# A change to a kernel

A Trainium2 kernel in Tile for eight cores. Each change is traced through the code before it is run; then its result is given, and at the end why.

## The inputs

From the reference program:

~~~python
D_MODEL = 2048
BATCH = 1
SEQ = 256
DEPTH = 1
PLE_DIM = 256
SC_WIDTH = D_MODEL // 2
SC_KERNEL = 3
CF_WIDTH = D_MODEL // 2
CF_KERNEL = 31
GLA_HEADS = 4
GLA_KEY_DIM = D_MODEL // 2
GLA_VAL_DIM = D_MODEL
GLA_DK = GLA_KEY_DIM // GLA_HEADS
GLA_DV = GLA_VAL_DIM // GLA_HEADS
GLA_GATE_RANK = 16
GLA_GATE_NORMALIZER = 16.0
GLA_CHUNK = 64
D_FF = -(-8 * D_MODEL // (3 * 256)) * 256
EPS = 1e-6
IN_SPLITS = (SC_WIDTH, SC_WIDTH, SC_WIDTH,
             CF_WIDTH, CF_WIDTH,
             GLA_KEY_DIM, GLA_KEY_DIM, GLA_VAL_DIM,
             GLA_VAL_DIM, GLA_GATE_RANK,
             D_MODEL, D_MODEL, D_MODEL)
IN_COLS = sum(IN_SPLITS)
kernel_name = "hybrid_conv_conformer_gla_trunk"
_drawn_inputs = setup_float32
def setup_float32(seed: int = 0) -> dict:
    key = jax.random.key(0)
    ks = jax.random.split(key, 24)
    nrm = lambda k, shape, scale: jax.random.normal(k, shape, jnp.float32) * scale
    gain = lambda k, shape: 1.0 + 0.05 * jax.random.normal(k, shape, jnp.float32)
    L = DEPTH
    return {
        "x": nrm(ks[0], (BATCH, SEQ, D_MODEL), 1.0),
        "p": nrm(ks[1], (DEPTH, BATCH, SEQ, PLE_DIM), 1.0),
        "g_mix": gain(ks[2], (L, D_MODEL)),
        "w_in": nrm(ks[3], (L, D_MODEL, IN_COLS), D_MODEL ** -0.5),
        "sc_conv_w": nrm(ks[4], (L, SC_KERNEL, SC_WIDTH), SC_KERNEL ** -0.5),
        "sc_conv_b": nrm(ks[5], (L, SC_WIDTH), 0.01),
        "w_sc_out": nrm(ks[6], (L, SC_WIDTH, D_MODEL), SC_WIDTH ** -0.5),
        "cf_conv_w": nrm(ks[7], (L, CF_KERNEL, CF_WIDTH), CF_KERNEL ** -0.5),
        "cf_conv_b": nrm(ks[8], (L, CF_WIDTH), 0.01),
        "cf_ln_g": gain(ks[9], (L, CF_WIDTH)),
        "cf_ln_b": nrm(ks[10], (L, CF_WIDTH), 0.01),
        "w_cf_out": nrm(ks[11], (L, CF_WIDTH, D_MODEL), CF_WIDTH ** -0.5),
        "w_gla_gk": nrm(ks[12], (L, GLA_GATE_RANK, GLA_KEY_DIM), GLA_GATE_RANK ** -0.5),
        "b_gla_gk": nrm(ks[13], (L, GLA_KEY_DIM), 0.01),
        "g_gla_norm": gain(ks[14], (L, GLA_DV)),
        "w_gla_out": nrm(ks[15], (L, GLA_VAL_DIM, D_MODEL), GLA_VAL_DIM ** -0.5),
        "w_o": nrm(ks[16], (L, D_MODEL, D_MODEL), D_MODEL ** -0.5),
        "g_ffn": gain(ks[17], (L, D_MODEL)),
        "w_gate_up": nrm(ks[18], (L, D_MODEL, 2 * D_FF), D_MODEL ** -0.5),
        "w_down": nrm(ks[19], (L, D_FF, D_MODEL), D_FF ** -0.5),
        "g_ple": gain(ks[20], (L, D_MODEL)),
        "w_ple_gate": nrm(ks[21], (L, D_MODEL, D_MODEL), D_MODEL ** -0.5),
        "w_ple": nrm(ks[22], (L, PLE_DIM, D_MODEL), PLE_DIM ** -0.5),
        "g_final": gain(ks[23], (D_MODEL,)),
    }
def setup_float32(seed=0):
    import zlib
    import numpy as np
    out = dict(_drawn_inputs(seed))
    spreads = {}
    factors = {'sc_conv_b': 21.535,
     'cf_conv_b': 8.0,
     'cf_ln_g': 3.468,
     'cf_ln_b': 33.236,
     'b_gla_gk': 8.0,
     'g_gla_norm': 4.379,
     'g_ple': 30.682,
     'g_ffn': 3.052}
    for name, (base, spread) in spreads.items():
        noise = np.random.default_rng([zlib.crc32(name.encode()), seed]).standard_normal(out[name].shape)
        drawn = base * np.exp(spread * noise) if base else spread * noise
        out[name] = __import__('jax').numpy.asarray(drawn.astype(out[name].dtype))
    for name, factor in factors.items():
        out[name] = (out[name] * factor).astype(out[name].dtype)
    return out
def setup_inputs():
    return {k: jnp.asarray(v).astype(jnp.bfloat16) for k, v in setup_float32(0).items()}
~~~

## The kernel

This version passes the check below. Parts that the changes do not touch are left out, as marked.

~~~python
import numpy as np
import concourse.bass as bass
from concourse import mybir
from concourse.replica_groups import get_hbm_peer
G8 = [list(range(8))]
BF = mybir.dt.bfloat16
F32 = mybir.dt.float32
ACT = mybir.ActivationFunctionType
ALU = mybir.AluOpType
AX = mybir.AxisListType
CORES = ("core_a", "core_b", "hbm")
PAIRS = ("core_a", "core_b")
D = 2048
T = 256
P = 128
KT = D // P
EPS = 1e-6
O_SCB, O_SCC, O_SCX, O_CFA, O_CFG = 0, 1024, 2048, 3072, 4096
O_Q, O_K, O_V, O_G, O_LR = 5120, 6144, 7168, 9216, 11264
O_MA, O_MB, O_MC = 11280, 13328, 15376
SUB = 32
RD = float(D) ** -0.5
NB = T // SUB
# ... lines 24 to 45 left out
ET = mybir.EngineType
ORDER = {ET.PE, ET.DVE, ET.Activation, ET.SP}
def kernel(tc, ins, outs):
    nc = tc.nc
    out = outs[0]
    V, S, PE, GP = nc.vector, nc.scalar, nc.tensor, nc.gpsimd
    w_in = ins["w_in"]
    from contextlib import ExitStack
    with ExitStack() as st:
# ... lines 55 to 59 left out
        est = ExitStack()
        ep = est.enter_context(tc.sbuf_pool(name="early", bufs=1))
        tpool = [est.enter_context(tc.sbuf_pool(name="tmpe", bufs=8))]
        nbuf = [4, 2]
        class _TP:
            def tile(self, shape, dt, name, bufs=None):
                n_ = int(np.prod(shape[1:])) * (4 if dt == F32 else 2)
                if bufs == 1:
                    return ep.tile(shape, dt, name=name)
                tag, nb = ("f16", 8) if n_ <= 16 else ("f512", nbuf[0]) if n_ <= 512 else ("f1k", nbuf[1])
                return tpool[0].tile(shape, dt, name=name, tag=tag, bufs=nb)
        tp = _TP()
        def win_slice(off, width, k0=0, k1=KT):
            return w_in[0, k0 * P:k1 * P, bass.ds(off, width)].rearrange("(k p) c -> p k c", p=P)
        def wload(dst, src):
            nc.sync.dma_start(out=dst, in_=src)
# ... lines 76 to 79 left out
        identb = cst.tile([P, P], BF, name="identb")
        rows1 = cst.tile([KT, P], BF, name="rows1")
        wgk = cst.tile([17, 256], BF, name="wgk")
        mask0 = cst.tile([P, 2 * P], BF, name="mask0")
        ident32 = cst.tile([P, P], F32, name="ident32")
        xe = ap_.tile([P, 4 * D], BF, name="xe")
# ... lines 86 to 90 left out
        XC = [[(0, 1024), (1024, 1536), (1536, 2048)], [(0, 1024), (1024, 2048)]]
# ... lines 92 to 99 left out
        onesb = cst.tile([P, P], BF, name="onesb")
        V.memset(onesb[:], 1.0)
        pid_v = V.partition_id()
        NBK = 4
        SB = T // NBK
        KW = NBK * T
        mhalf = cst.tile([P, 4], F32, name="mhalf")
        V.memset(mhalf[:], -0.5)
        Kp = ep.tile([P, 2, KW + T], BF, name="Kp")
        rows = cst.tile([64, P], BF, name="rows")
        R_ = {}
        rload = []
        n = 0
        for nm, ap in (("cf_w", ins["cf_conv_w"][0]), ("sc_w", ins["sc_conv_w"][0]), ("sc_b", ins["sc_conv_b"][:, :]),
                       ("cf_b", ins["cf_conv_b"][:, :]),
                       ("ln_g", ins["cf_ln_g"][:, :]), ("ln_b", ins["cf_ln_b"][:, :]),
# ... lines 116 to 122 left out
        NR = n
        for n0, m, ap in rload[:6]:
            nc.gpsimd.dma_start(out=rows[n0:n0 + m, :], in_=ap)
        BIG = 12288
        def big(nm):
            return wp.tile([P, BIG], BF, name=nm, tag="big", bufs=5)
        def part(t, off, k, w):
            return t[:, off:off + k * w].rearrange("p (k c) -> p k c", c=w)
# ... lines 131 to 136 left out
        def load_win(dst, off):
            for k0 in (0, 8):
                wload(dst[:, k0:k0 + 8, :], win_slice(off, dst.shape[2], k0, k0 + 8))
# ... lines 140 to 150 left out
        x_own = ep.tile([P, 2, 256], BF, name="x_own")
        p_sb = cst.tile([P, 2, 256], BF, name="p_sb")
        gfin = cst.tile([P, 256], BF, name="gfin")
        w_ple = cst.tile([P, 2, 256], BF, name="w_ple")
        def load_k16(t, src):
            for k0 in (0, 8):
                wload(t[:, k0:k0 + 8, :], src[0, k0 * P:(k0 + 8) * P, :].rearrange("(k p) c -> p k c", p=P))
        def gate(dst, src):
            V.tensor_copy(dst, src)
        bg4 = big("bg4")
        wo, wpg = part(bg4, 0, KT, 256), part(bg4, 4096, KT, 256)
        HV = [(0, P), (P, T)]
        def vc(nm, i=0):
            return vec[:, R_[nm] + i:R_[nm] + i + 1]
        def rsqrt(dst, ms):
            return GP.tensor_tensor(dst, ms, mhalf[:, 0:ms.shape[1]], ALU.pow)
        def allgather(dst, src, pat, stream):
            with tc.collective(replica_groups=G8, shared_outs=[dst], sems=1, stream=stream) as cc:
                inc = cc.remote_dma_broadcast_einops(dst, src, remote_sem=cc.sems[0], repeat=pat)
                cc.wait_inc(cc.sems[0], inc, acquire=[dst])
                return cc.last_trigger
        def pairsend(dst, src, stream):
            with tc.collective(replica_groups=G8, shared_outs=[dst], sems=1, stream=stream) as cc:
                for arm in tc.SwitchCoreId([ET.Pool], n=128):
                    peer = get_hbm_peer(arm.pa)
                    cc.remote_dma(dst, src, remote_sem=cc.sems[0], pid=peer.peer_pid, routing_id=peer.peer_routing_id,
                                  dma_engine_mask=peer.peer_dma_mask)
                cc.wait_inc(cc.sems[0], 16, acquire=[dst])
        wps = pt.tile([P, P], F32, name="wps", tag="s0", bufs=1)
        for _ in range(40):
            PE.matmul(wps[:], lhsT=onesb[:], rhs=onesb[:], start=True, stop=True)
        gmix = cst.tile([P, KT], F32, name="gmix")
        hT = ep.tile([P, KT, T], BF, name="hT")
        ss = cst.tile([P, 2, 7], F32, name="ss")
        V.memset(ss[:], 0.0)
        V.memset(ss[:, :, 6:7], EPS)
        r0 = cst.tile([P, 2], F32, name="r0")
        dgr = ep.tile([P, 2, P], BF, name="dgr")
        CK = 31
        gbuf = ap_.tile([P, 2, 2112], BF, name="gbuf")
        gflat = gbuf[:].rearrange("p a b -> p (a b)")
        dgw = gflat[:, 0:CK * P].rearrange("p (k c) -> p k c", c=P)
        rsm = tp.tile([P, 2], F32, name="rsm", bufs=1)
        gm_ps = pt.tile([P, KT], BF, name="gm_ps", tag="t")
        PE.transpose(gm_ps[:], rows1[:], identb[:KT, :KT])
        def sq(h, q_):
            c0, c1 = XC[h][q_]
            cm, w_ = (c0 + c1) // 2, (c1 - c0) // 2
            V.scalar_tensor_tensor(gflat[:, 0:w_], x_sb[:, h, c0:cm], 1.0 / D, x_sb[:, h, c0:cm],
                                   ALU.mult, ALU.mult, accum_out=ss[:, h, q_ * 2:q_ * 2 + 1])
            S.activation(gflat[:, 1024:1024 + w_], x_sb[:, h, cm:c1], ACT.Square, scale=RD,
                         accum_out=ss[:, h, q_ * 2 + 1:q_ * 2 + 2])
        def rsum(h):
            V.tensor_reduce(rsm[:, h:h + 1], ss[:, h, :], AX.X, ALU.add)
            return rsqrt(r0[:, h:h + 1], rsm[:, h:h + 1])
        def diag(h):
            V.tensor_scalar(dgr[:, h, :], identb[:], r0[:, h:h + 1], None, ALU.mult)
        def trg(h, k0):
            tr = ps.tile([P, 4, P], F32, name="tr", tag="m")
            for j in range(4):
                PE.matmul(tr[:, j, :], lhsT=x_sb[:, h, (k0 + j) * P:(k0 + j + 1) * P], rhs=dgr[:, h, :],
                          start=True, stop=True)
            return tr
        def trv(h, k0, tr):
            if k0 % 8 == 0 or (h == 1 and k0 == 12):
                V.tensor_tensor(hT[:, k0:k0 + 4, h * P:(h + 1) * P], tr[:],
                                gmix[:, k0:k0 + 4].unsqueeze(2).to_broadcast([P, 4, P]), ALU.mult)
            else:
                for j in range(4):
                    S.activation(hT[:, k0 + j, h * P:(h + 1) * P], tr[:, j, :], ACT.Copy,
                                 scale=gmix[:, k0 + j:k0 + j + 1])
# ... lines 222 to 238 left out
        def colmm(dst, w, c0):
            for k in range(KT):
                PE.matmul(dst, lhsT=w[:, k, c0:c0 + P], rhs=hT[:, k, :], start=(k == 0), stop=(k == KT - 1))
        def colmm2(w):
            z = ps.tile([P, 2, T], F32, name="zp", tag="m")
            for t_ in range(2):
                colmm(z[:, t_, :], w, t_ * P)
            return z
        V.tensor_copy(ident32[:], identb[:])
        lrT = cst.tile([17, T], BF, name="lrT")
        V.memset(lrT[:], 1.0)
        vb = ep.tile([P, 2, 256], BF, name="vb")
        lrb = cst.tile([P, 2, 16], BF, name="lrb")
        def vmm(vp, h, k0, k1, c0=0, c1=272):
            for k in range(k0, k1):
                PE.matmul(vp[:, c0:c1], lhsT=hT[:, k, h * P:(h + 1) * P], rhs=wv[:, k, c0:c1],
                          start=(k == 0 and c0 == 0), stop=(k == KT - 1))
        vp = pt.tile([P, 272], F32, name="vp", tag="t")
        vmm(vp, 0, 0, 8, 0, 256)
# ... lines 258 to 260 left out
        vmm(vp, 0, 0, 8, 256, 272)
        V.memset(Kp[:], 0.0)
        vmm(vp, 0, 8, KT)
        S.copy(lrb[:, 0, :], vp[:, 256:272])
        S.copy(vb[:, 0, :], vp[:, 0:256])
        vp = ps.tile([P, 272], F32, name="vp", tag="m")
        vmm(vp, 1, 0, KT)
        S.copy(lrb[:, 1, :], vp[:, 256:272])
        qkp = ps.tile([P, T], F32, name="qkp", tag="m")
        qkq = ps.tile([P, T], F32, name="qkq", tag="m")
        gp = pt.tile([P, 2, T], F32, name="gp", tag="t")
        lps = pt.tile([16, T], BF, name="lps", tag="t")
        for k in range(KT):
            PE.matmul(qkp[:], lhsT=wqk[:, k, 0:P], rhs=hT[:, k, :], start=(k == 0), stop=(k == KT - 1))
            if k == 2:
                for h, (a, b) in enumerate(HV):
                    PE.transpose(lps[:, a:b], lrb[:, h, :], identb[:])
                S.copy(lrT[0:16, :], lps[:])
            if k == 8:
                for t_ in range(2):
                    PE.matmul(gp[:, t_, :], lhsT=wgk[:, t_ * P:(t_ + 1) * P], rhs=lrT[:], start=True, stop=True)
        for k in range(KT):
            PE.matmul(qkq[:], lhsT=wqk[:, k, P:2 * P], rhs=hT[:, k, :], start=(k == 0), stop=(k == KT - 1))
            if k == 7:
                v_ps = pt.tile([P, 64], BF, name="v_ps", tag="t")
                PE.transpose(v_ps[:, :NR], rows[:NR, :], identb[:NR, :NR])
                vec = cst.tile([P, 64], F32, name="vec")
        S.copy(vb[:, 1, :], vp[:, 0:256])
        qk2 = xe[:, 4096:5120].rearrange("p (a f) -> p a f", a=2)
        qkm = qk2[:, 0, :]
        F2 = [P, 2, T]
        ab = ep.tile(F2, F32, name="ab")
        mn = ep.tile(F2, F32, name="mn")
        V.tensor_scalar(mn[:], gp[:], 0.0, None, ALU.min)
        V.scalar_tensor_tensor(ab[:], mn[:], 2.0, gp[:], ALU.mult, ALU.subtract)
        S.preload_act_table_set("natural_log_exp_and_others")
        S.activation(ab[:], ab[:], ACT.Exp)
        S.activation(ab[:], ab[:], ACT.Ln, bias=1.0)
        V.tensor_copy(qkm[:, 0:T], qkp[:])
        V.tensor_copy(vec[:, :NR], v_ps[:, :NR])
        S.copy(qkm[:, T:2 * T], qkq[:])
        S.copy(wgo[0:1, 0, 0:1], qkm[0:1, T:T + 1])
        load_win(wgo, pid * 256 + O_G)
        S.preload_act_table_set("exp_and_others")
        V.tensor_tensor(mn[:], mn[:], ab[:], ALU.subtract)
        rq = qk2
        pairsend(qk2[:, 1, :], qkm, "qk")
        kz = ep.tile([P, 2, T], BF, name="kz")
        zer = ep.tile([P, T], F32, name="zer")
        with tc.issue_after(getattr(pw_i, "ins", pw_i)):
            GP.memset(zer[:], 0.0)
        bcum = ep.tile(F2, F32, name="bcum")
        for t_ in range(2):
            V.tensor_tensor_scan(bcum[:, t_, :], mn[:, t_, :], zer[:], 0.0, ALU.add, ALU.add)
        b4 = bcum[:].rearrange("p t (b s) -> p (t b) s", s=SB)
        ctr = b4[:, :, SB // 2 - 1:SB // 2]
        dd = ep.tile([P, 2 * NBK, SB], F32, name="dd")
        V.tensor_tensor(dd[:], b4, ctr.to_broadcast([P, 2 * NBK, SB]), ALU.subtract)
        V.tensor_scalar(dd[:], dd[:], 960.0, -960.0, ALU.min, ALU.max)
        bc16 = cst.tile([P, 2 * NBK], F32, name="bc16")
        V.tensor_scalar(bc16[:], ctr.rearrange("p a o -> p (a o)"), 1.0 / 16, None, ALU.mult)
        PT = 19
        for c0 in range(0, PT, 4):
            c1 = min(PT, c0 + 4)
            GP.tensor_tensor(dgw[:, c0:c1, :], identb[:].unsqueeze(1).to_broadcast([P, c1 - c0, P]),
                             vec[:, R_["cf_w"] + c0:R_["cf_w"] + c1].unsqueeze(2).to_broadcast([P, c1 - c0, P]), ALU.mult)
        def pairz(w, off, nm):
            z = colmm2(w)
            buf = xe[:, off:off + 1024].rearrange("p (a f) -> p a f", a=4)
            return z, buf
        def pairgo(z, buf, nm):
            S.copy(buf[:, 0:2, :], z[:])
            pairsend(buf[:, 2:4, :].rearrange("p a f -> p (a f)"), buf[:, 0:2, :].rearrange("p a f -> p (a f)"), nm)
        par = pid_v % 2
        cfz, cf4 = pairz(wcf, 5120, "cf")
        csig = zer
        u_pad = ep.tile([P, CK - 1 + T], BF, name="u_pad")
        V.memset(u_pad[:, 0:CK - 1], 0.0)
        en = ep.tile([P, 2, NBK, SB], BF, name="en")
        S.activation(en[:].rearrange("p t b s -> p (t b s)"), dd[:].rearrange("p b s -> p (b s)"), ACT.Exp, scale=-1.0 / 16)
        eq = ep.tile(F2, BF, name="eq")
        S.activation(eq[:].rearrange("p t s -> p (t s)"), dd[:].rearrange("p b s -> p (b s)"), ACT.Exp, scale=1.0 / 16)
        pairgo(cfz, cf4, "cf")
        S.copy(wma[0:1, 0, 0:1], cf4[0:1, 1, 0:1])
        load_win(wma, pid * 256 + O_MA)
        wload(p_sb[:], ins["p"][0, 0].rearrange("(h p) c -> p h c", p=P))
        wload(gfin[:], ins["g_final"][:].unsqueeze(0).to_broadcast([P, 256]))
        wload(w_ple[:], ins["w_ple"][0].rearrange("(k p) c -> p k c", p=P))
        scz, sc4 = pairz(wsc, 6144, "sc")
        V.tensor_copy(kz[:].rearrange("p t s -> p (t s)").unsqueeze(1), rq[:, bass.ds(1 - pid_v % 2, 1), :])
        Qp = ep.tile(F2, BF, name="Qp")
        V.scalar_tensor_tensor(Qp[:].rearrange("p t s -> p (t s)").unsqueeze(1), rq[:, bass.ds(pid_v % 2, 1), :], 0.0625,
                               eq[:].rearrange("p t s -> p (t s)").unsqueeze(1), ALU.mult, ALU.mult)
        Kd = Kp[:, :, 0:NBK * (T + SB)].rearrange("p t (b j) -> p t b j", j=T + SB)
        V.tensor_tensor(Kd[:, :, :, 0:SB], kz[:].rearrange("p t (b s) -> p t b s", s=SB), en[:], ALU.mult)
        eb = ep.tile([P, 2, NBK, T], BF, name="eb")
        for B in range(1, NBK):
            w_ = B * SB
            for t_ in range(2):
                S.activation(eb[:, t_, B, :w_], bcum[:, t_, :w_], ACT.Exp, scale=-1.0 / 16,
                             bias=bc16[:, t_ * NBK + B:t_ * NBK + B + 1])
            V.tensor_tensor(Kp[:, :, B * T:B * T + w_], kz[:, :, :w_], eb[:, :, B, :w_], ALU.mult)
        S.activation(csig[:].unsqueeze(1), cf4[:, bass.ds(2 - pid_s % 2, 1), :], ACT.Tanh, scale=0.5)
        V.tensor_scalar(csig[:], csig[:], 0.5, 0.5, ALU.mult, ALU.add)
        V.tensor_tensor(u_pad[:, CK - 1:].unsqueeze(1), cf4[:, bass.ds(3 * par, 1), :], csig[:].unsqueeze(1), ALU.mult)
        va = [ep.tile([P, T], F32, name=f"va{i}") for i in range(2)]
        vtaps = list(range(PT, CK))
        def vtap(n_):
            for _ in range(n_):
                if not vtaps:
                    return
                j = vtaps.pop(0)
                a_ = va[(j - PT) % 2]
                if j - PT == 0:
                    V.tensor_scalar(a_[:], u_pad[:, j:j + T], vc("cf_w", j), vc("cf_b"), ALU.mult, ALU.add)
                elif j - PT == 1:
                    V.tensor_scalar(a_[:], u_pad[:, j:j + T], vc("cf_w", j), None, ALU.mult)
                else:
                    V.scalar_tensor_tensor(a_[:], u_pad[:, j:j + T], vc("cf_w", j), a_[:], ALU.mult, ALU.add)
        vtap(3)
        pairgo(scz, sc4, "sc")
        S.copy(wmb[0:1, 0, 0:1], sc4[0:1, 1, 0:1])
        load_win(wmb, pid * 256 + O_MB)
        wload(wmc[:, 0:8, :], win_slice(pid * 256 + O_MC, 256, 0, 8))
        P0 = ep.tile([P, T], BF, name="P0")
        P1 = ep.tile([P, P], BF, name="P1")
        s0 = pt.tile([P, T], F32, name="s0", tag="s0", bufs=1)
        s1 = pt.tile([P, P], F32, name="s1", tag="s1", bufs=1)
        for B in range(NBK):
            for t_ in range(2):
                PE.matmul(s0[:, B * SB:(B + 1) * SB], lhsT=Kp[:, t_, B * T:B * T + P],
                          rhs=Qp[:, t_, B * SB:(B + 1) * SB], start=(t_ == 0), stop=(t_ == 1))
        HB = NBK // 2
        for B in range(HB, NBK):
            for t_ in range(2):
                PE.matmul(s1[:, (B - HB) * SB:(B - HB + 1) * SB], lhsT=Kp[:, t_, B * T + P:B * T + 2 * P],
                          rhs=Qp[:, t_, B * SB:(B + 1) * SB], start=(t_ == 0), stop=(t_ == 1))
        V.scalar_tensor_tensor(P0[:], s0[:], 1e30, mask0[:], ALU.min, ALU.mult)
        V.scalar_tensor_tensor(P1[:], s1[:], 1e30, mask0[:, 0:P], ALU.min, ALU.mult)
        vtap(12)
        V.tensor_tensor(va[0][:], va[0][:], va[1][:], ALU.add)
        cv = ps.tile([P, T], F32, name="cv", tag="m")
        for j in range(PT):
            PE.matmul(cv[:], lhsT=dgw[:, j, :], rhs=u_pad[:, j:j + T], start=(j == 0), stop=(j == PT - 1))
        oT = mn
        st6 = cst.tile([P, 6], F32, name="st6")
        sqo = ep.tile(F2, BF, name="sqo")
        op_ = ps.tile(F2, F32, name="op_", tag="m")
        for e in range(2):
            PE.matmul(op_[:, e, :], lhsT=vb[:, 0, e * P:(e + 1) * P], rhs=P0[:], start=True, stop=False)
            PE.matmul(op_[:, e, P:T], lhsT=vb[:, 1, e * P:(e + 1) * P], rhs=P1[:], start=False, stop=True)
        S.copy(oT[:], op_[:])
        S.activation(sqo[:].rearrange("p e t -> p (e t)"), op_[:].rearrange("p e t -> p (e t)"), ACT.Square)
        cacc = ep.tile([P, T], F32, name="cacc")
        cb = ep.tile(F2, BF, name="cb")
        V.tensor_tensor(cacc[:], cv[:], va[0][:], ALU.add)
        S.copy(cb[:, 0, :], cacc[:])
        V.tensor_tensor(cb[:, 1, :], cacc[:], cacc[:], ALU.mult)
        bps = ps.tile([P, T], F32, name="bps", tag="m")
        colmm(bps[:], wscb, 0)
        sp = pt.tile([P, 6], F32, name="sp", tag="t")
        for h in range(2):
            for e in range(2):
                PE.matmul(sp[:, 4 + h:5 + h], lhsT=sqo[:, e, h * P:(h + 1) * P], rhs=onesb[:, 0:1], start=(e == 0), stop=(e == 1))
        gz = ps.tile([P, 2, T], F32, name="zp", tag="m")
        for k in range(KT):
            PE.matmul(gz[:, 0, :], lhsT=wgo[:, k, 0:P], rhs=hT[:, k, :], start=(k == 0), stop=(k == KT - 1))
            if k == 8:
                for h in range(2):
                    for q_ in range(2):
                        PE.matmul(sp[:, q_ * 2 + h:q_ * 2 + h + 1], lhsT=cb[:, q_, h * P:(h + 1) * P], rhs=onesb[:, 0:1], start=True, stop=True)
                V.tensor_copy(st6[:], sp[:])
        colmm(gz[:, 1, :], wgo, P)
        stg = ap_.tile([P, 8, 6], F32, name="stg")
        allgather(stg[:], st6[:], "R p f -> S p R f", "st")
        gate(wmc[0:1, 8, 0:1], st6[0:1, 0:1])
        wload(wmc[:, 8:16, :], win_slice(pid * 256 + O_MC, 256, 8, 16))
        wload(x_own[:], ins["x"][0, :, bass.ds(pid * 256, 256)].rearrange("(h p) c -> p h c", p=P))
        wload(woc[:, 0:8, :], ins["w_sc_out"][0].rearrange("(k p) c -> p k c", p=P))
        wload(woc[:, 8:16, :], ins["w_cf_out"][0].rearrange("(k p) c -> p k c", p=P))
        load_k16(wgla, ins["w_gla_out"])
        wload(wo[:, 0:8, :], ins["w_o"][0, 0:8 * P, :].rearrange("(k p) c -> p k c", p=P))
        s_pad = ep.tile([P, 2 + T], F32, name="s_pad")
        V.memset(s_pad[:, 0:2], 0.0)
        V.tensor_tensor(s_pad[:, 2:].unsqueeze(1), sc4[:, bass.ds(3 * par, 1), :], sc4[:, bass.ds(2 - par, 1), :], ALU.mult)
        sacc = tp.tile([P, T], F32, name="sacc", bufs=1)
        V.tensor_scalar(sacc[:], s_pad[:, 0:T], vc("sc_w", 0), vc("sc_b"), ALU.mult, ALU.add)
        V.scalar_tensor_tensor(sacc[:], s_pad[:, 1:1 + T], vc("sc_w", 1), sacc[:], ALU.mult, ALU.add)
        cs4 = cst.tile([P, 4], F32, name="cs4")
        V.tensor_reduce(cs4[:], stg[:, :, 0:4].rearrange("p r f -> p f r"), AX.X, ALU.add)
        mr = cst.tile([P, 6], F32, name="mr")
        mu = mr[:, 0:2]
        V.tensor_scalar(mu, cs4[:, 0:2], 1.0 / 1024, None, ALU.mult)
        mu2 = cst.tile([P, 2], F32, name="mu2")
        V.tensor_tensor(mu2[:], mu, mu, ALU.mult)
        var = cst.tile([P, 4], F32, name="var")
        V.scalar_tensor_tensor(var[:, 0:2], cs4[:, 2:4], 1.0 / 1024, mu2[:], ALU.mult, ALU.subtract)
        go2 = cst.tile([P, 2], F32, name="go2")
        V.tensor_reduce(go2[:], stg[:, bass.ds(pid_v // 2 * 2, 2), 4:6].rearrange("p r f -> p f r"), AX.X, ALU.add)
        V.tensor_scalar(var[:, 2:4], go2[:], 1.0 / 512, None, ALU.mult)
        V.tensor_scalar(var[:], var[:], EPS, None, ALU.add)
        rsqrt(mr[:, 2:6], var[:])
        V.scalar_tensor_tensor(sacc[:], s_pad[:, 2:2 + T], vc("sc_w", 2), sacc[:], ALU.mult, ALU.add)
        msg1 = [ap_.tile([P, 4, P], BF, name=f"msg1_{h}") for h in range(2)]
        for h, (a, b) in enumerate(HV):
            V.tensor_tensor(msg1[h][:, 0, :], sacc[:, a:b], bps[:, a:b], ALU.mult)
        th = ab
        S.activation(th[:].rearrange("p e t -> p (e t)"), gz[:].rearrange("p e t -> p (e t)"), ACT.Tanh, scale=0.5)
        V.tensor_scalar(th[:], th[:], 0.5, 0.5, ALU.mult, ALU.add)
        hl = tp.tile([P, 8], BF, name="hl")
        V.tensor_copy(hl[:, 0:6], mr[:])
# ... lines 472 to 476 left out
        for e in range(2):
            V.scalar_tensor_tensor(th[:, e, :], gz[:, e, :], vc("gn", e), th[:, e, :], ALU.mult, ALU.mult)
        V.tensor_tensor(oT[:], oT[:], th[:], ALU.mult)
        sm = ap_.tile([P, 3, 2, T], BF, name="sm")
        def mgate(i, mz=None, cols=slice(0, T)):
            if mz is None:
                mz = colmm2(wm[i])
            mt = tp.tile(F2, BF, name="mt")
            S.activation(mt[:].rearrange("p e t -> p (e t)"), mz[:].rearrange("p e t -> p (e t)"), ACT.Tanh, scale=0.5)
            V.tensor_scalar(sm[:, i, :, :], mt[:], 0.5, 0.5, ALU.mult, ALU.add)
        mz0 = ps.tile(F2, F32, name="mz0", tag="m")
        colmm(mz0[:, 0, :], wm[0], 0)
        dgf = dg.rearrange("p n c -> p (n c)")
        B1 = pt.tile([P, 4 * P], F32, name="B1", tag="t")
        B2 = pt.tile([P, 2 * P], F32, name="B2", tag="t")
# ... lines 492 to 498 left out
        for h, (a, b) in enumerate(HV):
            V.tensor_tensor(cacc[:, a:b], cacc[:, a:b], B1[:, a:b], ALU.subtract)
            V.tensor_tensor(cacc[:, a:b], cacc[:, a:b], B1[:, T + a:T + b], ALU.mult)
            V.tensor_scalar(cacc[:, a:b], cacc[:, a:b], vc("ln_g"), vc("ln_b"), ALU.mult, ALU.add)
            ct = tp.tile([P, P], F32, name="ct")
            S.activation(ct[:], cacc[:, a:b], ACT.Tanh, scale=0.5)
            V.tensor_tensor(msg1[h][:, 2:4, :], oT[:, :, a:b], B2[:, a:b].unsqueeze(1).to_broadcast([P, 2, P]), ALU.mult)
            V.tensor_scalar(ct[:], ct[:], 0.5, 0.5, ALU.mult, ALU.add)
            V.tensor_tensor(msg1[h][:, 1, :], cacc[:, a:b], ct[:], ALU.mult)
        mgate(0, mz0)
        y1 = []
        for h in range(2):
            if h == 0:
# ... lines 512 to 517 left out
                y1.append([e_.rearrange("p r (s t) -> p r s t", s=2) for e_ in evf])
            else:
                ev = xe[:, 4096:8192].rearrange("p (r s t) -> p r s t", r=8, s=4)
                allgather(ev.rearrange("p r s t -> p r (s t)"), msg1[h][:].rearrange("p s t -> p (s t)"),
# ... lines 522 to 524 left out
        bgg, bgu = big("bgg"), big("bgu")
        wgu = [part(bgg, 0, KT, 704), part(bgu, 0, KT, 704)]
        pid704 = pid * 704
        FC = 256
        def load_gu(j, i, k0, k1):
            c0, c1 = ((0, FC), (FC, 704))[j]
            wload(wgu[i][:, k0:k1, c0:c1],
                  w_gu[0, k0 * P:k1 * P, bass.ds(pid704 + i * 5632 + c0, c1 - c0)].rearrange("(k p) c -> p k c", p=P))
        gate(wo[0:1, 8, 0:1], msg1[1][0:1, 1, 0:1])
# ... lines 534 to 536 left out
        xoT = cst.tile([P, 2, T], F32, name="xoT")
        pT = cst.tile([P, 2, T], BF, name="pT")
        def tr4(src, dst):
            xp = pt.tile([P, 2, T], BF, name="xp", tag="t")
            for c in range(2):
                for h in range(2):
                    PE.transpose(xp[:, c, h * P:(h + 1) * P], src[:, h, c * P:(c + 1) * P], identb[:])
            S.copy(dst[:], xp[:])
        tr4(x_own, xoT)
        def mhalf_gate(h):
            a, b = HV[h]
            mz = ps.tile([P, 2, P], F32, name="mzh", tag="m")
            for c in range(2):
                for k in range(KT):
                    PE.matmul(mz[:, c, :], lhsT=wmc[:, k, c * P:(c + 1) * P], rhs=hT[:, k, a:b], start=(k == 0), stop=(k == KT - 1))
            mt = tp.tile([P, 2, P], BF, name="mth")
            S.activation(mt[:], mz[:], ACT.Tanh, scale=0.5)
            V.tensor_scalar(sm[:, 2, :, a:b], mt[:], 0.5, 0.5, ALU.mult, ALU.add)
        mhalf_gate(0)
        g2 = []
        for h, (a, b) in enumerate(HV):
            ev = y1[h]
            msg2 = ap_.tile([P, 2, P], BF, name=f"msg2_{h}")
            t1s = []
            for c in range(2):
                cs = slice(c * P, (c + 1) * P)
                u12 = ps.tile([P, 2, P], F32, name="up", tag="m")
                for i in range(2):
                    for r in range(8):
                        PE.matmul(u12[:, i, :], lhsT=woc[:, i * 8 + r, cs], rhs=ev[0][:, r, i, :], start=(r == 0), stop=(r == 7))
                t1 = tp.tile([P, P], F32, name="t1")
                t2 = tp.tile([P, P], F32, name="t2")
                V.tensor_tensor(t1[:], u12[:, 0, :], sm[:, 0, c, a:b], ALU.mult)
                V.tensor_tensor(t2[:], u12[:, 1, :], sm[:, 1, c, a:b], ALU.mult)
                V.tensor_tensor(t1[:], t1[:], t2[:], ALU.add)
                t1s.append((t1, t2))
            for c in range(2):
                cs = slice(c * P, (c + 1) * P)
                t1, t2 = t1s[c]
                u3 = ps.tile([P, P], F32, name="up3", tag="m")
                for r in range(8):
                    for e in range(2):
                        PE.matmul(u3[:], lhsT=wgla[:, r * 2 + e, cs], rhs=ev[1][:, r, e, :],
                                  start=(r == 0 and e == 0), stop=(r == 7 and e == 1))
                V.tensor_tensor(t2[:], u3[:], sm[:, 2, c, a:b], ALU.mult)
                V.tensor_tensor(msg2[:, c, :], t1[:], t2[:], ALU.add)
            ev2 = gbuf[:, h, 0:2048].rearrange("p (r f) -> p r f", r=8)
            allgather(ev2, msg2[:].rearrange("p s t -> p (s t)"), "R p f -> S p R f", f"b{h}")
            g2.append(ev2)
            if h == 0:
                gate(wgu[0][0:1, 8, 0:1], msg2[0:1, 1, 0:1])
                load_gu(0, 0, 8, 16)
                load_gu(0, 1, 0, 8)
                load_gu(0, 1, 8, 12)
                mhalf_gate(1)
            else:
                gate(wgu[1][0:1, 12, 0:1], msg2[0:1, 1, 0:1])
                load_gu(0, 1, 12, 16)
        est.close()
# ... lines 596 to 598 left out
        x1 = lp_.tile([P, 2, T], F32, name="x1")
        class Send:
            def __init__(self, xv, gname, h, stream, half=1.0):
                self.half = half
                self.xv, self.gname, self.h, self.stream = xv, gname, h, stream
                self.msg = lp_.tile([P, 2, P], BF, name=f"msg{stream}_{h}")
                self.sq = lp_.tile([P, 2, P], BF, name=f"sq{stream}_{h}")
                self.st = lp_.tile([P, 1], F32, name=f"st{stream}_{h}")
                self.st8 = lp_.tile([P, 9], F32, name=f"st8{stream}_{h}")
                V.memset(self.st8[:, 8:9], EPS / half ** 2)
            def put(self, c, ps_=None):
                a, b = HV[self.h]
                if ps_ is None:
                    V.tensor_scalar(self.msg[:, c, :], self.xv[:, c, a:b], vc(self.gname, c), None, ALU.mult)
                S.activation(self.sq[:, c, :], self.xv[:, c, a:b], ACT.Square, scale=RD / self.half)
            def go(self, dst):
                allgather(dst, self.msg[:].rearrange("p c t -> p (c t)"), "R p f -> S p R f", f"{self.stream}{self.h}")
                return dst
            def stat(self):
                sp = pt.tile([P, 1], F32, name="sp", tag="t")
                for c in range(2):
                    PE.matmul(sp[:], lhsT=self.sq[:, c, :], rhs=onesb[:, 0:1], start=(c == 0), stop=(c == 1))
                V.tensor_copy(self.st[:], sp[:])
                allgather(self.st8[:, 0:8].unsqueeze(2), self.st[:], "R p f -> S p R f", f"s{self.stream}{self.h}")
            def rs(self):
                s8 = tp.tile([P, 1], F32, name="s8")
                V.tensor_reduce(s8[:], self.st8[:], AX.X, ALU.add)
                r = tp.tile([P, 1], F32, name="rr")
                self.pw = rsqrt(r[:], s8[:])
                return r
        def g4buf(nm):
            return lp_.tile([P, 8, 256], BF, name=nm, tag="g4", bufs=2)[:]
        def gslot(i):
            return gbuf[:, i, 0:2048].rearrange("p (r f) -> p r f", r=8)
        g3 = []
        cs_ = []
        g3d = [g4buf("ev3_0"), g4buf("ev3_1")]
        prev = None
        for h, (a, b) in enumerate(HV):
            snd = Send(x1, "g_ffn", h, "c")
            for c in range(2):
                xp_ = ps.tile([P, P], F32, name="xp_", tag="m")
                for k in range(KT):
                    PE.matmul(xp_[:], lhsT=wo[:, k, c * P:(c + 1) * P], rhs=g2[h][:, k // 2, (k % 2) * P:(k % 2 + 1) * P],
                              start=(k == 0), stop=(k == KT - 1))
                V.tensor_tensor(x1[:, c, a:b], xp_[:], xoT[:, c, a:b], ALU.add)
                snd.put(c)
                if h == 0 and c == 0:
                    tr4(p_sb, pT)
            g3.append(snd.go(g3d[h]))
            cs_.append(snd)
            if h == 0:
                pw = lp_.tile([P, 2, 256], BF, name="pw")
                for h in range(2):
                    pp = ps.tile([P, 256], F32, name="pp", tag="m")
                    for c in range(2):
                        PE.matmul(pp[:], lhsT=pT[:, c, h * P:(h + 1) * P], rhs=w_ple[:, c, :], start=(c == 0), stop=(c == 1))
                    S.mul(pw[:, h, :], pp[:], 0.5)
                snd.stat()
                gate(wgu[0][0:1, 0, FC:FC + 1], snd.st[0:1, 0:1])
                load_gu(1, 0, 0, 4)
                load_gu(1, 0, 4, 8)
        wrem = lp_.tile([P, KT, P], BF, name="wrem")
        R1s = [lp_.tile([P, P], F32, name=f"R1_{h}") for h in range(2)]
        def ffn_r(h):
            r1 = cs_[h].rs()
            hl = tp.tile([P, 2], BF, name="hl1")
            V.tensor_copy(hl[:, 0:1], r1[:])
            V.tensor_tensor(hl[:, 1:2], r1[:], hl[:, 0:1], ALU.subtract)
            dg = tp.tile([P, 2, P], BF, name="dg")
            V.tensor_tensor(dg[:], identb[:].unsqueeze(1).to_broadcast([P, 2, P]),
                            hl[:].unsqueeze(2).to_broadcast([P, 2, P]), ALU.mult)
            return dg
        def ffn_b(h, dg):
            bp = pt.tile([P, P], F32, name="bp", tag="t")
            for i in range(2):
                PE.matmul(bp[:], lhsT=onesb[:], rhs=dg[:, i, :], start=(i == 0), stop=(i == 1))
            S.copy(R1s[h][:], bp[:])
        dgs = {0: ffn_r(0)}
        def ffmm(fp, h, w, cs):
            evb = g3[h]
            for k in range(KT):
                PE.matmul(fp, lhsT=w[:, k, cs], rhs=evb[:, k // 2, (k % 2) * P:(k % 2 + 1) * P],
                          start=(k == 0), stop=(k == KT - 1))
        pm3 = lp_.tile([P, 3], F32, name="pm3")
        pm = lp_.tile([P, 2], F32, name="pm")
        V.memset(pm3[:], 1.0)
        V.memset(pm3[:, 1:2], 0.0)
        V.tensor_copy(pm[:], pm3[:, bass.ds(par, 2)])
        msg4s = [[lp_.tile([P, 2 + 2 * j, P], BF, name=f"msg4_{h}{j}") for j in range(2)] for h in range(2)]
        ev4s = [xe[:, 0:6144], lp_.tile([P, 6144], BF, name="ev4_1")[:]]
        rps = [xe[:, 6144 + 512 * h:6656 + 512 * h].rearrange("p (q t) -> p q t", q=4) for h in range(2)]
        def ffn_half(h, j):
            msg4, R1 = msg4s[h][j], R1s[h]
            ev4 = ev4s[h][:, j * 2048:2048 + j * 4096].rearrange("p (r s t) -> p r s t", r=8, s=2 + 2 * j)
            def evac(i, gsrc, usrc, np_):
                g_ = tp.tile([P, P], F32, name="g_")
                V.tensor_tensor(g_[:np_, :], gsrc, R1[:np_, :], ALU.mult)
                s_ = tp.tile([P, P], F32, name="s_")
                S.activation(s_[:np_, :], g_[:np_, :], ACT.Silu)
                u_ = tp.tile([P, P], F32, name="u_")
                if np_ == P:
                    V.tensor_tensor(u_[:], usrc, R1[:], ALU.mult)
                else:
                    S.copy(u_[0:64, :], usrc)
                    V.tensor_tensor(u_[0:64, :], u_[0:64, :], R1[0:64, :], ALU.mult)
                if np_ == P:
                    V.tensor_tensor(msg4[:, i, :], s_[:], u_[:], ALU.mult)
                else:
                    for q_ in range(2):
                        V.scalar_tensor_tensor(msg4[q_ * 64:q_ * 64 + 64, i, :], s_[0:64, :], pm[0:64, q_:q_ + 1], u_[0:64, :],
                                               ALU.mult, ALU.mult)
            def ug(i):
                FU = ps.tile([P, P], F32, name="FU", tag="m")
                ffmm(FU[:], h, wgu[1], slice((2 * j + i) * P, (2 * j + i + 1) * P))
                evac(i, FG[:, i, :], FU[:], P)
            FG = ps.tile([P, 3, P], F32, name="FG", tag="m")
            for i in range(2 + j):
                ffmm(FG[:, i, :], h, wgu[0], slice((2 * j + i) * P, (2 * j + i + 1) * P))
                if j == 0 and i == 0:
                    if h == 0:
                        cs_[1].stat()
                        gate(wgu[0][0:1, 8, FC:FC + 1], cs_[1].st[0:1, 0:1])
                        load_gu(1, 0, 8, 12)
                        load_gu(1, 0, 12, 16)
                        for k0 in range(0, KT, 4):
                            load_gu(1, 1, k0, k0 + 4)
            if j == 0:
                ffn_b(h, dgs[h])
            if j == 1 and h == 0:
                V.tensor_copy(wrem[:, :, 64:128], wgu[1][:, :, 640:704])
            ug(0)
            if j == 0 and h == 0:
                dgs[1] = ffn_r(1)
            ug(1)
            if j == 1:
                FR = ps.tile([P, P], F32, name="FR", tag="m")
                ffmm(FR[:], h, wrem, slice(0, P))
                evac(3, FR[0:64, :], FR[64:128, :], 64)
                ug(2)
            allgather(ev4.rearrange("p r s t -> p r (s t)"), msg4[:].rearrange("p s t -> p (s t)"),
                      "R p f -> S p R f", f"d{h}{j}")
            g4[h].append(ev4)
        g4 = [[], []]
        bgd = big("bgd")
        wdn = part(bgd, 0, 48, 256)
        wdv = ins["w_down"][0].rearrange("(r f) c -> f r c", f=704)
        def load_dn(b_):
            if b_ < 5:
                wload(wdn[:, b_ * 8:b_ * 8 + 8, :], wdv[b_ * P:b_ * P + P, :, :])
            else:
                wd2 = wdv[640:704, :, :].rearrange("f (q o) c -> o f q c", o=2)
                for o in range(2):
                    wload(wdn[o * 64:o * 64 + 64, 40:44, :], wd2[o])
        ffn_half(0, 0)
        gate(wdn[0:1, 0, 0:1], msg4s[0][0][0:1, 1, 0:1])
        for b_ in range(2):
            load_dn(b_)
        ffn_half(1, 0)
        gate(wdn[0:1, 16, 0:1], msg4s[1][0][0:1, 1, 0:1])
        load_dn(2)
        S.copy(wrem[:, :, 0:64], wgu[0][:, :, 640:704])
        ffn_half(0, 1)
        gate(wdn[0:1, 24, 0:1], msg4s[0][1][0:1, 2, 0:1])
        for b_ in range(3, 6):
            load_dn(b_)
        ffn_half(1, 1)
        gate(wpg[0:1, 0, 0:1], msg4s[1][1][0:1, 2, 0:1])
        load_k16(wpg, ins["w_ple_gate"])
        x1g = xe[:, 7168:8192].bitcast(F32).rearrange("p (c t) -> p c t", c=2)
        for c in range(2):
            V.tensor_scalar(x1g[:, c, :], x1[:, c, :], vc("g_ple", c), None, ALU.mult)
        x2 = lp_.tile([P, 2, T], F32, name="x2")
        x2s = [lp_.tile([P, 256], F32, name=f"x2s_{h}") for h in range(2)]
        def x2tr(h):
            x2t = ps.tile([P, 256], F32, name="x2t", tag="m")
            for c in range(2):
                PE.transpose(x2t[:, c * P:(c + 1) * P], x2[:, c, HV[h][0]:HV[h][1]], ident32[:])
            S.copy(x2s[h][:], x2t[:])
            V.tensor_tensor(x2s[h][:], x2s[h][:], pw[:, h, :], ALU.add)
        g5 = []
        es_ = []
        prev = None
        for h, (a, b) in enumerate(HV):
            snd = Send(x2, "g_ple", h, "e", 0.5)
            dps = [ps.tile([P, P], F32, name="dp_", tag="m") for c in range(2)]
            for j in range(2):
                if j == 1:
                    rem = g4[h][1][:, :, 3, :].rearrange("p (q o) t -> p o q t", o=2)
                    V.tensor_tensor(rps[h], rem[:, 0], rem[:, 1], ALU.add)
                for c in range(2):
                    cs = slice(c * P, (c + 1) * P)
                    for i in range(2 + 2 * j):
                        b_ = 2 * j + i
                        for r in range(4 if b_ == 5 else 8):
                            if b_ == 5:
                                PE.matmul(dps[c][:], lhsT=wdn[:, 40 + r, cs], rhs=rps[h][:, r, :], start=False, stop=(r == 3))
                            else:
                                PE.matmul(dps[c][:], lhsT=wdn[:, b_ * 8 + r, cs], rhs=g4[h][j][:, r, i, :],
                                          start=(b_ == 0 and r == 0), stop=False)
                        if j == 0 and i == 1 and c == 0 and prev is not None:
                            prev.stat()
                            x2tr(0)
                    if j == 1:
                        V.scalar_tensor_tensor(snd.msg[:, c, :], dps[c][:], vc("g_ple", c), x1g[:, c, a:b], ALU.mult, ALU.add)
                        V.tensor_tensor(x2[:, c, a:b], dps[c][:], x1[:, c, a:b], ALU.add)
                        snd.put(c, dps[c])
            g5.append(snd.go(gslot(h)))
            es_.append(snd)
            prev = snd
        def plemm(h, gp_, c0, c1):
            for k in range(KT):
                PE.matmul(gp_, lhsT=g5[h][:, k // 2, (k % 2) * P:(k % 2 + 1) * P], rhs=wpg[:, k, c0:c1],
                          start=(k == 0), stop=(k == KT - 1))
                if h == 0 and c0 == 0 and k == 12:
                    es_[1].stat()
                    x2tr(1)
        m6 = [lp_.tile([P, 256], BF, name=f"msg6_{h}") for h in range(2)]
        s6 = [lp_.tile([P, 3], F32, name=f"s6_{h}") for h in range(2)]
        s68 = [lp_.tile([P, 8, 3], F32, name=f"s68_{h}") for h in range(2)]
        ev6s = [lp_.tile([P, 8, 256], BF, name=f"ev6_{h}", tag="g4", bufs=2) for h in range(2)]
        def ple_tanh(h, gp_, rh):
            th = tp.tile([P, gp_.shape[1]], BF, name="thp")
            S.activation(th[:], gp_, ACT.Tanh, scale=rh[:])
            return th
        def ple_x3(h, th, c0, c1):
            t = tp.tile([P, c1 - c0], BF, name="thw")
            V.tensor_tensor(t[:], th[:], pw[:, h, c0:c1], ALU.mult)
            x3 = tp.tile([P, c1 - c0], F32, name="x3")
            V.tensor_tensor(x3[:], t[:], x2s[h][:, c0:c1], ALU.add)
            return x3
        def ple_sq(h, x3, j):
            sqx = tp.tile([P, x3.shape[1]], BF, name="sqx")
            S.activation(sqx[:], x3[:], ACT.Square, scale=RD, accum_out=s6[h][:, j:j + 1])
        def ple_m6(h, x3, c0, c1):
            V.tensor_tensor(m6[h][:, c0:c1], x3[:], gfin[:, c0:c1], ALU.mult)
        r3s = [lp_.tile([P, 2], F32, name=f"r3_{h}") for h in range(2)]
        sjk = lp_.tile([P, 24], F32, name="sjk")
        def fin_r(h):
            s8 = r3s[h][:, 0:1]
            if h == 0:
                S.activation(sjk[:], s68[h][:].rearrange("p r f -> p (r f)"), ACT.Copy, accum_out=s8)
            else:
                V.tensor_reduce(s8, s68[h][:], AX.XY, ALU.add)
            rsqrt(r3s[h][:, 1:2], s8)
        def finish(h, q0, q1):
            a = HV[h][0]
            r3 = r3s[h][q0:q1, 1:2]
            eb6 = ev6s[h][:].rearrange("p r f -> p (r f)")
            ob = xe[:, 6144 * (1 - h):6144 * (1 - h) + 2048]
            V.tensor_scalar(ob[q0:q1, 0:1664], eb6[q0:q1, 0:1664], r3, None, ALU.mult)
            S.activation(ob[q0:q1, 1664:2048], eb6[q0:q1, 1664:2048], ACT.Copy, scale=r3)
            nc.sync.dma_start(out=out[0, a + q0:a + q1, :], in_=ob[q0:q1, :])
        def send6(h):
            t_ = allgather(s68[h][:], s6[h][:], "R p f -> S p R f", f"sf{h}")
            with tc.issue_after(t_.ins):
                dsts = [ev6s[h][q_ * 64:q_ * 64 + 64] for q_ in range(2)]
                with tc.collective(replica_groups=G8, shared_outs=dsts, sems=2, stream=f"f{h}") as cc:
                    incs = [cc.remote_dma_broadcast_einops(dsts[q_], m6[h][q_ * 64:q_ * 64 + 64, :], remote_sem=cc.sems[q_],
                                                           repeat="R p f -> S p R f") for q_ in range(2)]
                    for q_ in range(2):
                        cc.wait_inc(cc.sems[q_], incs[q_], acquire=[dsts[q_]])
# ... lines 861 to 863 left out
        def gate_half(h, j, rh):
            gp_ = ps.tile([P, P], F32, name="gp", tag="m")
            plemm(h, gp_[:], j * P, (j + 1) * P)
            return ple_tanh(h, gp_[:], rh)
        CH = [(0, P), (P, 2 * P)]
# ... lines 869 to 894 left out
~~~

## The check

Each version is built for the chip and then run in the instruction-level simulator with its race detector on. The run must end, and the outputs must be finite and agree with the reference within bounds. A version can fail by a data race, a semaphore race, a deadlock, NaN or inf, wrong values, a read of memory that it has not written, or a refusal by the build. The simulator fills memory that was never written with NaN and refuses most reads of bytes that still belong to an earlier tile. Tile gives a tile its slot at its first write; tiles of one tag take their slots in the order in which the code first writes them, while other ready work may be reordered; a deadlock over slots is found when the kernel is built.

## Change 1, to the kernel above

~~~diff
--- before.py
+++ after.py
@@ -319,7 +319,7 @@
         V.tensor_scalar(dd[:], dd[:], 960.0, -960.0, ALU.min, ALU.max)
         bc16 = cst.tile([P, 2 * NBK], F32, name="bc16")
         V.tensor_scalar(bc16[:], ctr.rearrange("p a o -> p (a o)"), 1.0 / 16, None, ALU.mult)
-        PT = 19
+        PT, DT = 14, 24
         for c0 in range(0, PT, 4):
             c1 = min(PT, c0 + 4)
             GP.tensor_tensor(dgw[:, c0:c1, :], identb[:].unsqueeze(1).to_broadcast([P, c1 - c0, P]),
@@ -364,7 +364,7 @@
         V.tensor_scalar(csig[:], csig[:], 0.5, 0.5, ALU.mult, ALU.add)
         V.tensor_tensor(u_pad[:, CK - 1:].unsqueeze(1), cf4[:, bass.ds(3 * par, 1), :], csig[:].unsqueeze(1), ALU.mult)
         va = [ep.tile([P, T], F32, name=f"va{i}") for i in range(2)]
-        vtaps = list(range(PT, CK))
+        vtaps = list(range(PT, DT))
         def vtap(n_):
             for _ in range(n_):
                 if not vtaps:
@@ -379,6 +379,10 @@
                     V.scalar_tensor_tensor(a_[:], u_pad[:, j:j + T], vc("cf_w", j), a_[:], ALU.mult, ALU.add)
         vtap(3)
         pairgo(scz, sc4, "sc")
+        gacc = ep.tile([P, T], F32, name="gacc")
+        GP.tensor_scalar(gacc[:], u_pad[:, DT:DT + T], vc("cf_w", DT), None, ALU.mult)
+        for j in range(DT + 1, CK):
+            GP.scalar_tensor_tensor(gacc[:], u_pad[:, j:j + T], vc("cf_w", j), gacc[:], ALU.mult, ALU.add)
         S.copy(wmb[0:1, 0, 0:1], sc4[0:1, 1, 0:1])
         load_win(wmb, pid * 256 + O_MB)
         wload(wmc[:, 0:8, :], win_slice(pid * 256 + O_MC, 256, 0, 8))
@@ -399,6 +403,7 @@
         V.scalar_tensor_tensor(P1[:], s1[:], 1e30, mask0[:, 0:P], ALU.min, ALU.mult)
         vtap(12)
         V.tensor_tensor(va[0][:], va[0][:], va[1][:], ALU.add)
+        V.tensor_tensor(va[0][:], va[0][:], gacc[:], ALU.add)
         cv = ps.tile([P, T], F32, name="cv", tag="m")
         for j in range(PT):
             PE.matmul(cv[:], lhsT=dgw[:, j, :], rhs=u_pad[:, j:j + T], start=(j == 0), stop=(j == PT - 1))
~~~

### Trace

1. The hunks in order.
 - Hunk 1: `PT = 19` becomes `PT, DT = 14, 24`. It alters the `dgw` build loop on GpSimd, the parity base in `vtap`, and the `cv` matmul count.
 - Hunk 2: `vtaps` becomes `range(14, 24)`, ten taps on VectorE.
 - Hunk 3: new `gacc`, [128, 256] F32 in `ep` (bufs=1), 1024 bytes per partition; one `GP.tensor_scalar` and six `GP.scalar_tensor_tensor`, reading `u_pad` and `vec`, placed after `pairgo(scz, sc4, "sc")`.
 - Hunk 4: a VectorE add of `gacc` into `va[0]`.

2. Are all 31 taps covered once? TensorE takes j = 0..13 with `start=(j == 0), stop=(j == PT - 1)`, so stop falls on 13. VectorE takes 14..23. GpSimd takes 24 by `tensor_scalar`, then `range(25, 31)` = 25..30. The sum is 14 + 10 + 7 = 31, with no overlap.

3. `dgw` build: c0 = 0, 4, 8, 12; the last trip has c1 = min(14, 16) = 14, width 2. Slots 0..13 are written, and `cv` reads `dgw[:, j, :]` for 0..13. Every slot read is written.

4. VectorE parity: j=14 gives index 0, `va[0]`, with bias `vc("cf_b")`; j=15 gives `va[1]` by `tensor_scalar`; j=16 accumulates into `va[0]`; j=23 has (23-14)%2 = 1, so `va[1]`. `vtap(3)` consumes 14, 15, 16; `vtap(12)` has seven left and returns at `if not vtaps`. Both accumulators are written before `va[0] + va[1]`. The bias enters once, since `gacc` starts with no bias.

5. Bounds: for j=30, `u_pad[:, 30:286]`; `u_pad` is [P, 286]. The edge fits. The first 30 columns come from `V.memset`, the others from the `cf4` product, both written earlier in the code.

6. `vec` columns: `vc("cf_w", 24)` is `vec[:, R_["cf_w"]+24 : +25]`. The old VectorE taps read the same columns up to 30, and `V.tensor_copy(vec[:, :NR], v_ps[:, :NR])` writes them before. F32 [P,1] scalars in SBUF.

7. Is each GpSimd operand legal? `u_pad` BF, `gacc` F32, `vec` F32, all SBUF; no PSUM operand, so the rule against GpSimd touching PSUM is met. `tensor_scalar` on GpSimd with a pointer scalar is an elementwise form. Is `scalar_tensor_tensor` a legal GpSimd instruction? The kernel's printed GpSimd compute uses `GP.tensor_tensor` and `GP.memset`; every printed `scalar_tensor_tensor` is on `V`. The Trainium skill's GPSIMD page names `tensor_tensor`, `tensor_copy`, `memset`, `iota` and gathers among GpSimd work, but does not say that this fused three-operand form exists there or that it is missing. The VectorE page treats `scalar_tensor_tensor` as a VectorE instruction in its list for the two-quadrant check. This stays open: the printed lines neither show a refusal nor a use.

8. Ordering of `gacc`: seven GpSimd instructions chain in place, each core working on its own 16 partitions, as the GPSIMD page of the Trainium skill says; no partition crosses cores. Tile adds the dependency waits: each `scalar_tensor_tensor` reads `gacc` written before it. The VectorE add reads `gacc[:]` after tap 30 through a tracked dependency. In-place output equals in1 exactly, element for element, as in `vtap`.

9. Neighbours on the Pool queue: `pairsend` uses `tc.SwitchCoreId([ET.Pool], n=128)`, so the "sc" exchange is issued there too, and it is written before the new chain. The chain waits for `u_pad`, which waits for the "cf" exchange, issued earlier on Pool. Could a later Pool instruction be needed for `u_pad`? `u_pad` needs `cf4` and `csig`, both from the "cf" pairsend ahead of it. Does the "sc" pairsend depend on `gacc`? It needs only `scz`. The later "st" allgather comes from `st6`, which needs `cacc`, hence `gacc`: forward only. No cycle closes. `csig = zer` has its GP memset and scan earlier.

10. Race with the collectives: `gacc` is local, not a `shared_outs` buffer, and `u_pad` is not a remote destination. No peer writes either.

11. Space: `gacc` adds 1 KiB per partition to `early`; the full total cannot be formed since pools are partly left out. The growth is small. The pool is closed at `est.close()`, after the only reader.

12. Values: `gacc` is F32; products are bf16 by F32 as on VectorE. `V.tensor_tensor(va[0][:], va[0][:], gacc[:], ALU.add)` precedes `cacc = cv + va[0]`. The convolution equals the former one up to rounding order.

13. Weighing: counts, bounds, ordering and values all close. The one unsettled place is `GP.scalar_tensor_tensor`, certain on every schedule if the build lacks it on that engine, yet no printed line or skill statement refuses it. The riskiest new access is VectorE's read of `gacc`, closed by the tracked dependency on tap 30. The forecast is a pass, with build refusal as the main remaining risk.

Verdict before the run: it passes the check (chance of passing: 62 in 100).

### Result

The version was refused by the build.

~~~text
ValueError: I-930: Engine Pool is invalid for TensorScalarPtr instruction. Must be DVE. A scalar_tensor_tensor runs only on the Vector engine (DVE), and the compiler refuses the program. Use nc.vector.scalar_tensor_tensor
~~~

## Trying a fix

Step 7 left open whether `GP.scalar_tensor_tensor` exists. I-930 settles it: Pool is invalid for TensorScalarPtr, so the six lines for taps 25 to 30 are refused. A repair can use Pool forms already printed: `GP.tensor_tensor` with a broadcast column, here also in place of tap 24's pointer scalar.

~~~diff
--- before.py
+++ after.py
@@ -381,7 +381,8 @@
         pairgo(scz, sc4, "sc")
         gacc = ep.tile([P, T], F32, name="gacc")
-        GP.tensor_scalar(gacc[:], u_pad[:, DT:DT + T], vc("cf_w", DT), None, ALU.mult)
+        GP.tensor_tensor(gacc[:], u_pad[:, DT:DT + T], vc("cf_w", DT).to_broadcast([P, T]), ALU.mult)
         for j in range(DT + 1, CK):
-            GP.scalar_tensor_tensor(gacc[:], u_pad[:, j:j + T], vc("cf_w", j), gacc[:], ALU.mult, ALU.add)
+            GP.tensor_tensor(csig[:], u_pad[:, j:j + T], vc("cf_w", j).to_broadcast([P, T]), ALU.mult)
+            GP.tensor_tensor(gacc[:], gacc[:], csig[:], ALU.add)
         S.copy(wmb[0:1, 0, 0:1], sc4[0:1, 1, 0:1])
         load_win(wmb, pid * 256 + O_MB)
~~~

Every tap on Pool now uses `GP.tensor_tensor`, as the `dgw` build does with bf16 and F32 inputs. `csig` is F32 [128, 256] and, in the printed lines, last read by the `u_pad` product, so it serves as scratch at no added space; Tile orders the reuse. The risks are the two-dimensional broadcast, the 1 KiB of `gacc`, which the refusal may have hidden, and a left-out reader of `csig`. A pass is likely. Chance of passing: 84 in 100.

The patched version passed the check.

The run confirms that the build accepts every tap on Pool as `GP.tensor_tensor`; the patched version was not run on a chip. The patch cures the fault and keeps all seven Pool taps, giving up the fused form: 13 Pool instructions stand for seven. "The six lines for taps 25 to 30" are one line run six times. No run kept `GP.tensor_scalar` for tap 24 with the other lines mended, so the need to replace that line is not proven.

## Why change 1 failed

The engine alone decides here: by the message's own rule a `scalar_tensor_tensor` runs only on the Vector engine, whatever its operands, order or waits. Before the change every printed one was issued on `V`, and Pool's elementwise arithmetic was `GP.tensor_tensor`. The message states its rule for the fused form; it also names the instruction `TensorScalarPtr`, but nothing printed shows whether `GP.tensor_scalar` with a pointer scalar becomes that instruction, so whether it would be refused stays open.

On a chip. The build refuses this version, so no program exists and nothing reaches a chip.

The trace in hindsight. Step 7 reached the deciding place and let it go. It asked "Is `scalar_tensor_tensor` a legal GpSimd instruction?", noted that every printed use is on `V`, and left it open. Step 13 turned that open question into a forecast of a pass because "no printed line or skill statement refuses it", taking the lack of a refusal for permission. The printed evidence leaned the other way: the elementwise arithmetic that the kernel gives to Pool in the printed lines is `GP.tensor_tensor`, and the change moves a fused form to an engine where nothing printed shows it. A breach of a legality rule fails on every schedule, so the open question deserved more weight than "the main remaining risk".

Step 7 also passed `GP.tensor_scalar` in one sentence without a printed use. The patched version replaced it, so whether it would build stays untested.

The counts in steps 2 to 5 stand: 14 + 10 + 7 = 31 taps, and `u_pad[:, 30:286]` fits 286 columns. The patched version keeps that split.

To carry over. When a change moves an instruction to another engine, check that this engine accepts that very instruction: `scalar_tensor_tensor` builds only on the Vector engine, and Pool's use of `tensor_tensor` does not carry over to it.
